# A change to a kernel

A Trainium2 kernel in raw Bass. Each change is traced through the code before it is run; then its result is given, and at the end why.

## The inputs

From the reference program:

~~~python
D_MODEL = 1024
BATCH = 1
SEQ = 256
DEPTH = 1
HG_HEADS = 4
HG_KDIM = 128
HG_VDIM = 128
HG_F = HG_HEADS * HG_KDIM
HG_V = HG_HEADS * HG_VDIM
HG_CHUNK = 64
MLA_HEADS = 8
MLA_NOPE = 64
MLA_ROPE = 32
MLA_VDIM = 64
MLA_QK = MLA_NOPE + MLA_ROPE
MLA_Q_RANK = 256
MLA_KV_RANK = 128
ATTN_BLOCK = 128
ROPE_THETA = 10000.0
N_GROUPS = 8
EXPERTS_PER_GROUP = 8
N_EXPERTS = N_GROUPS * EXPERTS_PER_GROUP
TOP_K = 2
D_EXPERT = 256
MOE_BLOCK = 128
PLE_DIM = 256
EPS = 1e-6
IN_WIDTHS = (HG_F, HG_F, HG_F, HG_V, HG_V, MLA_Q_RANK, MLA_KV_RANK, MLA_ROPE, D_MODEL, D_MODEL)
D_IN = HG_F * 3 + HG_V * 2 + MLA_Q_RANK + MLA_KV_RANK + MLA_ROPE + 2 * D_MODEL
GRID_W = 64
CTX_LEN = 256
CONV_W = 1024
CONV_K = 3
N_HEADS = 16
HEAD_DIM = 64
ATTN_W = N_HEADS * HEAD_DIM
WIN_ROWS_MAX = 8
WIN_COLS = 16
ROPE_BASE = 10000.0
N_BRANCH = 2
IN_SIZES = [CONV_W] * 4 + [ATTN_W] * 4 + [D_MODEL] * N_BRANCH
IN_COLS = sum(IN_SIZES)
K_OFF = 4 * CONV_W + ATTN_W
V_END = 4 * CONV_W + 3 * ATTN_W
def setup_inputs(seed=0):
    out = dict(first_inputs(seed))
    for name, value in second_inputs(seed + 1).items():
        if name != "x":
            out[name + "_2"] = value
    return out
def setup_inputs(seed=0):
    import zlib
    import numpy as np
    out = dict(_drawn_inputs(seed))
    spreads = {}
    factors = {'mla_qa_norm': 3.095,
     'mla_kva_norm': 3.132,
     'q_norm': 4.651,
     'k_norm': 4.314,
     'b_rg': 13.382,
     'b_re': 24.449,
     'conv_b_2': 8.0,
     'rpb_2': 31.596,
     'hg_lb': 3.985,
     'ln_ple': 4.85,
     'b_mod_2': 3.412,
     'post_g_2': 3.894}
    for name, (base, spread) in spreads.items():
        noise = np.random.default_rng([zlib.crc32(name.encode()), seed]).standard_normal(out[name].shape)
        drawn = base * np.exp(spread * noise) if base else spread * noise
        out[name] = __import__('jax').numpy.asarray(drawn.astype(out[name].dtype))
    for name, factor in factors.items():
        out[name] = (out[name] * factor).astype(out[name].dtype)
    return out
~~~

## The kernel

This version passes the check below. Parts that the changes do not touch are left out, as marked.

~~~python
from contextlib import ExitStack
import numpy as np
import concourse.bass as bass
from concourse import mybir
F32 = mybir.dt.float32
I32 = mybir.dt.int32
U8 = mybir.dt.uint8
ALU = mybir.AluOpType
ACT = mybir.ActivationFunctionType
AX_X = mybir.AxisListType.X
P = 128
T = 256
TT = T // P
D = 1024
DK = D // P
EPS = 1e-6
# ... lines 17 to 21 left out
NG, EPG = 8, 8
FE = 256
SLOT = 64
# ... lines 25 to 28 left out
GW, ROWS, WIN = 64, 4, 16
C_B, C_C, C_X, C_ZA, C_Q, C_K, C_V, C_ZB, C_GA, C_GB = [1024 * i for i in range(10)]
TOEP = (2 * GW - 1) * ROWS
# ... lines 32 to 35 left out
VEC_ROWS, _at = {}, 0
for _name, _n in (("pre_g_2", 8), ("b_mod_2", 16), ("conv_w_2", 24), ("conv_b_2", 8), ("c_2", 8), ("c_ctx_2", 8),
                  ("ln_mix", 8), ("ln_ple", 8), ("mla_qa_norm", 2), ("mla_kva_norm", 1), ("hg_lb", 16)):
    VEC_ROWS[_name] = (_at, _n)
# ... lines 40 to 47 left out
def constants():
# ... lines 49 to 63 left out
    half = HD // 2
# ... lines 65 to 92 left out
def build(nc, a, out):
    with ExitStack() as ctx:
        sems = {}
        def S(name):
            if name not in sems:
                sems[name] = ctx.enter_context(nc.semaphore(name))
            return sems[name]
        def sb(name, shape, dt=F32):
            return ctx.enter_context(nc.sbuf_tensor(name, shape, dt))
        ring = sb("ring", [P, RING, 2048])
        X = sb("X", [P, TT, D])
        HN = sb("HN", [P, TT, D])
# ... lines 105 to 107 left out
        VROW = sb("VROW", [P, P])
# ... lines 109 to 113 left out
        LNM = sb("LNM", [P, DK])
        PG = sb("PG", [P, D])
# ... lines 116 to 140 left out
        def const(name):
            at, n = CONST_COLS[name]
            return CST[:, at:at + n]
        def vec(name, k=0, n=1):
            at = VEC_ROWS[name][0] + k
            return VEC[:, at:at + n]
        def over(ap, *shape):
            return ap.to_broadcast([P] + list(shape))
        ident = const("ident")
# ... lines 150 to 184 left out
        MRW = area(M0 + 11840, 2, 256)
        E0 = 6144
        SEL = area(E0, TT, P)
        XG = area(E0 + 256, DK, SLOT)
        STR = area(E0 + 768, T)
# ... lines 190 to 192 left out
        YY = area(E0 + 2560, 512)
# ... lines 194 to 197 left out
        GA = area(E0 + 12304, DK, T)
# ... lines 199 to 213 left out
        YF = area(E0 + 10256, TT, D)
# ... lines 215 to 220 left out
        NHALF = small(32)
        ss = {n: small(2) for n in ("x", "hm", "ctx", "ple", "two", "y")}
        rs = {n: small(2) for n in ss}
        SSL, RSL = small(4), small(4)
        SS2, SSY = small(TT, 4), small(TT, 4)
# ... lines 226 to 235 left out
        WT = small(TT, 8)
# ... lines 237 to 241 left out
        B = [ctx.enter_context(nc.psum_tensor(f"bank{i}", [P, 512], F32)) for i in range(8)]
# ... lines 243 to 246 left out
        results = []
        def fill(src, name, feature=True, ncols=256):
# ... lines 249 to 296 left out
        of = {}
# ... lines 298 to 304 left out
        emptied, _n = {}, {"dve": 0, "act": 0}
# ... lines 306 to 311 left out
        def wait_result(eng, i):
            n, v = ready_sem(i)
            eng.wait_ge(S(n), v)
        bank_no = [2 + n % 2 if r[0] in ("gate", "kc", "vc") else n % 4 for n, r in enumerate(results)]
        def bank_of(i):
            return B[bank_no[i]]
        def bank_before(i):
            return max((j for j in range(i) if bank_no[j] == bank_no[i]), default=None)
        PAIRS = EPG // 2
# ... lines 321 to 353 left out
        def slot_view(f):
            _, k, n = fills[f]
            return ring[:, slot_of(f), 0:k * n].rearrange("p (k n) -> p k n", k=k)
        EARLY, SMALL = 16 * 12, 16 * 11
        NORMS = ["x", "lat", "ctx", "qk", "o", "hm", "ple", "two", "y"]
        NORMED = [n for n in NORMS if n not in ("ple", "y")]
        TURNS = ["x", "ctx", "hm", "ple", "two"]
        def nth(tag, seq=NORMS):
            return seq.index(tag) + 1
# ... lines 363 to 384 stand in the diff
                        sp.wait_ge(S("res_a"), last_result[f - RING] + 1)
                    sp.dma_start(slot_view(f), fills[f][0]).then_inc(S(f"arr_a{slot_of(f)}"), 16)
            stream_a()
            def expert_dma(j, g, extra=False):
                kind, e, half = moe_order[j]
                dst = expert_slot(j, extra)
                arrived = S("arr_extra") if extra else S(f"arr_m{moe_slot(j)}")
                if kind == "down":
                    src = a["w2"][0, bass.ds(g * EPG + e, 1), :, :].rearrange("o (c p) n -> p (o c) n", p=P)
                    sp.dma_start(dst.rearrange("p (c n) -> p c n", c=2), src).then_inc(arrived, 16)
                else:
                    name = ("w1", "w3")[half]
                    src = a[name][0, bass.ds(g * EPG + e, 1), :, :].rearrange("o (p k) n -> p (o k) n", p=P)
                    sp.dma_start(dst.rearrange("p (k n) -> p k n", k=DK), src).then_inc(arrived, 16)
            for j in (4, 5, 6, 0, 1, 2, 3, 7, 8, 9, 10, 12, 13, 11):
                if j in EXTRA or j < MRING - RING:
                    sp.wait_ge(S("merged"), 4)
                else:
                    sp.wait_ge(S("res_a"), last_result[NA - MRING + j] + 1)
                expert_dma(j, 0, extra=j in EXTRA)
            for j in range(MRING + len(EXTRA), NM):
                sp.wait_ge(S("moe_used"), j - MRING + 1)
                expert_dma(j, 0)
            sp.wait_ge(S("table"), 1)
            rounds = sp.value_load(RT[0:1, 0:1], min_val=4, max_val=ROUNDS)
            with sp.Fori(0, rounds - 1) as r:
                g = sp.value_load(RT[0:1, bass.ds(r + 2, 1)], min_val=0, max_val=NG - 1)
                for j in range(NM):
                    sp.wait_ge(S("moe_used"), r * NM + (NM + j - MRING + 1))
                    expert_dma(j, g)
            used = sp.value_load(RT[0:1, 14:15], min_val=4 * NM - RING, max_val=ROUNDS * NM)
            for f in range(NA, NA + NC_):
                if f - NA < RING:
                    sp.wait_ge(S("moe_used"), used + (f - NA + 1))
                else:
# ... lines 420 to 428 stand in the diff
            else:
                pe.wait_ge(S(f"arr_c{slot_of(f)}"), 16 * ((f - NA) // RING + 1))
        @block.tensor
        def _(pe):
            def wait_bank(i):
                if bank_before(i) is not None:
                    e, n = emptied[bank_before(i)]
                    pe.wait_ge(S("emptied_" + e), n)
            def product(i, act, first=None, parts=(0, 1)):
                name, f, c0, feature, n = results[i]
                if first is None and 0 in parts:
# ... lines 440 to 442 left out
                w, bank = slot_view(f), bank_of(i)
# ... lines 444 to 454 left out
            def products(name, act):
                for i in of[name]:
                    product(i, act)
            def turn_rows(src, first_bank=4):
                for k in range(DK):
                    for t in range(TT):
                        mm = pe.transpose(B[first_bank + k // 2][:, (k % 2) * T + t * P:(k % 2) * T + t * P + P], src(k, t), ident)
                    if k % 2 == 1:
                        mm.then_inc(S("turned"), 1)
            def cols(tile):
                return lambda k, t: tile[:, t, k * P:k * P + P]
            pe.wait_ge(S("early_in"), EARLY)
            pe.wait_ge(S("early_in"), EARLY)
            pe.transpose(B[0][:, 0:NVEC], VROW[0:NVEC, :], ident[0:NVEC, 0:NVEC]).then_inc(S("vec_ps"), 1)
            pe.wait_ge(S("normed"), nth("x", NORMED))
            turn_rows(cols(HN))
            pe.wait_ge(S("hT_dve"), 4)
            pe.wait_ge(S("hT_act"), 4)
# ... lines 473 to 475 left out
            pe.wait_ge(S("normed"), nth("lat", NORMED))
# ... lines 477 to 486 left out
            def modulation(i):
                wait_bank(i)
                wait_slot(pe, results[i][1])
# ... lines 490 to 495 left out
            def modulation_sum(u):
                pe.wait_ge(S("emptied_act"), emptied[of["mod"][u]][1])
                row = MRW[:, u % 2, :]
# ... lines 499 to 517 left out
            pe.wait_ge(S("normed"), nth("qk", NORMED))
# ... lines 519 to 554 left out
            for i in range(of["gate"][0] - 4, of["gate"][0]):
                pe.wait_ge(S("emptied_" + emptied[i][0]), emptied[i][1])
# ... lines 557 to 563 left out
            pe.wait_ge(S("normed"), nth("ctx", NORMED))
# ... lines 565 to 605 left out
            pe.wait_ge(S("normed"), nth("o", NORMED))
# ... lines 607 to 615 left out
            pe.wait_ge(S("emptied_dve"), emptied[of["out"][-1]][1])
# ... lines 617 to 638 left out
            products("pp", PTR)
            def slot_in(j, r):
# ... lines 641 to 643 left out
                        pe.wait_ge(S("arr_extra"), 16 * len(EXTRA))
                    else:
                        pe.wait_ge(S(f"arr_m{n}"), slot_after[j])
                else:
# ... lines 648 to 670 stand in the diff
                        pe.wait_ge(S("hid"), at(PAIRS, p - 1))
                    js = [moe_index[("up", 2 * p + e, 0)] for e in range(2)]
                    for j in js:
                        slot_in(j, r)
                        slot_in(j + 1, r)
                    for k in range(DK):
                        for e in range(2):
                            pair = expert_pair(js[e], isinstance(r, int) and js[e] in EXTRA)
                            w = pair.rearrange("p w (k n) -> p w k n", k=DK)[:, :, k, :]
                            mm = pe.matmul(bank[e * SLOT:e * SLOT + SLOT, :].rearrange("p (w n) -> p w n", w=2),
                                           XG[:, k, :], w, start=(k == 0), stop=(k == DK - 1))
                            if k == DK - 1:
                                mm.then_inc(S("moe_used"), 2)
                def turn_hidden(p):
                    pe.wait_ge(S("hid"), at(PAIRS, p + 1))
                    for c in range(2):
                        mm = pe.transpose(B[6 + p % 2][:, c * P:c * P + P], HHR[:, p % 2, c * P:c * P + P], ident)
                    mm.then_inc(S("hht_ps"), 1)
                def down(p):
                    pe.wait_ge(S("hht"), at(PAIRS, p + 1))
                    for e in range(2):
# ... lines 692 to 694 left out
                        for c in range(2):
                            for half in range(2):
                                mm = pe.matmul(B[5][half * SLOT:half * SLOT + SLOT, :],
                                               HHT[:, p % 2, c, e * SLOT:e * SLOT + SLOT], w[:, c, half * 512:half * 512 + 512],
# ... lines 699 to 719 stand in the diff
            with pe.Fori(1, rounds) as r:
                moe_round(r)
            pe.wait_ge(S("moe_x"), rounds + 0)
            turn_rows(cols(X))
            pe.wait_ge(S("pleT_dve"), 4)
            pe.wait_ge(S("pleT_act"), 4)
            for i in of["ple"]:
                product(i, HT, first=True)
            pe.wait_ge(S("normed"), nth("two", NORMED))
            turn_rows(cols(HN))
            pe.wait_ge(S("twoT"), 8)
            for name in ("zb", "ga", "gb", "za", "b", "c", "xin"):
                products(name, HT)
            def rotate(m):
                i = (of["q2"] + of["k2"])[m]
                pe.wait_ge(S("emptied_act"), emptied[i][1])
# ... lines 736 to 748 left out
            for i in of["v2"]:
                pe.wait_ge(S("emptied_" + emptied[i][0]), emptied[i][1])
            products("yconv", YA)
            for i in of["yconv"]:
                pe.wait_ge(S("emptied_" + emptied[i][0]), emptied[i][1])
# ... lines 754 to 778 left out
            for u in range(H2):
# ... lines 780 to 783 left out
                for n in (2 * u, 2 * u + 1):
# ... lines 785 to 787 left out
                    for kt in range(4):
                        mm = pe.transpose(B[6 + n % 2][:, kt * P:kt * P + P], PR2[:, n % 4, kt * P:kt * P + P], ident)
                    mm.then_inc(S("na_pT"), 1)
            values2(H2 // 2 - 1)
# ... lines 792 to 798 stand in the diff
                for t in range(TT):
                    ins = nc.scalar.activation(HN[:, t, :], src[:, t, :], ACT.Square, accum_out=ss[tag][:, t:t + 1])
                ins.then_inc(S("sumsq"), 1)
            def turned(tag, done, gain):
                for k in range(4, 8):
                    if k % 2 == 0:
# ... lines 805 to 812 stand in the diff
            act.dma_start(POSI[:], a["positions"].rearrange("o (t p) -> p (o t)", p=P),
                          allow_slow_non_contiguous=True).then_inc(S("small_in"), 16)
            act.dma_start(MSF, a["masks"].rearrange("p a b -> p (a b)"))\
               .then_inc(S("masks_in"), 16)
            act.dma_start(RB[:, 0:8], a["b_rg"][0].partition_broadcast(P)).then_inc(S("small_in"), 16)
            act.dma_start(RB[:, 8:72], a["b_re"][0].partition_broadcast(P)).then_inc(S("small_in"), 16)
            act.dma_start(RW[:, :, 0:8], a["w_rg"][0].rearrange("(p k) n -> p k n", p=P)).then_inc(S("small_in"), 16)
            act.dma_start(RW[:, :, 8:72], a["w_re"][0].rearrange("(p k) n -> p k n", p=P)).then_inc(S("small_in"), 16)
# ... lines 821 to 828 stand in the diff
            act.wait_ge(S("emptied_dve"), emptied[of["ckv"][0]][1])
            for t in range(TT):
                nc.scalar.activation(CQT[:, t, :], CQ[:, t, :], ACT.Square, accum_out=SSL[:, t:t + 1])
            for t in range(TT):
                ins = nc.scalar.activation(CKT[:, t * P:t * P + P], CK[:, t, 0:P], ACT.Square, accum_out=SSL[:, 2 + t:3 + t])
            ins.then_inc(S("sumsq"), 1)
# ... lines 835 to 840 left out
            for n, i in enumerate(of["f"]):
                wait_result(act, i)
                nc.scalar.activation(SF[:, 2 * n:2 * n + 2, :].rearrange("p a t -> p (a t)"), bank_of(i)[:, :],
# ... lines 844 to 847 left out
            ins.then_inc(S("sumsq"), 1)
            for n, i in enumerate(of["ukv"]):
                wait_result(act, i)
                nc.scalar.activation(KV[:, :, 256 * n:256 * n + 256], bank_of(i)[:, :].rearrange("p (t c) -> p t c", t=TT),
                                     ACT.Copy).then_inc(S("emptied_act"), 1)
            for i in range(of["q"][0], of["gate"][0]):
# ... lines 854 to 859 left out
                elif name == "v":
                    nc.scalar.activation(V[:, :, 256 * n:256 * n + 256], bank_of(i)[:, :].rearrange("p (t c) -> p t c", t=TT),
                                         ACT.Copy).then_inc(S("emptied_act"), 1)
# ... lines 863 to 865 left out
                else:
                    if n >= 2:
                        act.wait_ge(S("mod_sum"), n - 1)
                    nc.scalar.activation(MRW[:, n % 2, :], bank_of(i)[:, 0:256], ACT.Copy).then_inc(S("emptied_act"), 1)
                if i == of["mod"][3]:
                    act.wait_ge(S("sumsq"), nth("ctx"))
                    act.wait_ge(S("emptied_dve"), emptied[of["uq"][-1]][1])
                    nc.scalar.activation(SQ[:, 0], QKM[:, 0].rearrange("p t (h d) -> p (t h) d", h=MH), ACT.Square)
                    act.wait_ge(S("km"), 1)
                    nc.scalar.activation(SQ[:, 1], QKM[:, 1].rearrange("p t (h d) -> p (t h) d", h=MH), ACT.Square)\
                      .then_inc(S("sumsq"), 1)
            act.wait_ge(S("fgate"), 1)
            nc.scalar.activation(SF[:, :, :], SF[:, :, :], ACT.Ln).then_inc(S("logf"), 1)
            for h in range(0, MH, 2):
                act.wait_ge(S("qkT_ps"), h + 1)
                nc.scalar.activation(QKT[0:QK, h, :], B[4 + h % 4][0:QK, :], ACT.Copy).then_inc(S("qkT_even"), 1)
# ... lines 882 to 887 left out
            def context_values(n):
                i = of["vc"][n]
                wait_result(act, i)
                nc.scalar.activation(VC[:, :, 256 * n:256 * n + 256], bank_of(i)[:, :].rearrange("p (t c) -> p t c", t=TT),
                                     ACT.Copy).then_inc(S("emptied_act"), 1)
# ... lines 893 to 922 left out
            act.wait_ge(S("emptied_act"), emptied[of["kc"][-1]][1])
            act.dma_start(KC.rearrange("p a t -> p (a t)"), HN[:].rearrange("p a t -> p (a t)")).then_inc(S("kc_in"), 16)
# ... lines 925 to 930 left out
            nc.scalar.activation(OSQ, OO.rearrange("p t h v -> p (t h) v"), ACT.Square).then_inc(S("sumsq"), 1)
# ... lines 932 to 935 left out
            act.wait_ge(S("normed"), nth("o", NORMED))
            act.dma_start(PRAW[:], a["p"][0, 0].rearrange("(t p) d -> p t d", p=P)).then_inc(S("p_in"), 16)
            act.wait_ge(S("kc_in"), 16)
            act.wait_ge(S("emptied_dve"), emptied[of["out"][-1]][1])
            sumsq(X, "hm")
            act.wait_ge(S("small_in"), SMALL)
            turned("hm", "rT_act", lambda k: LNM[:, k:k + 1])
            act.wait_ge(S("pT_ps"), 1)
            nc.scalar.activation(PTR.rearrange("p a t -> p (a t)"), B[6][:, :], ACT.Copy).then_inc(S("pT"), 1)
            def embedding(n):
                i = of["pp"][n]
                wait_result(act, i)
                nc.scalar.activation(PP[:, :, 256 * n:256 * n + 256], bank_of(i)[:, :].rearrange("p (t c) -> p t c", t=TT),
                                     ACT.Copy).then_inc(S("emptied_act"), 1)
# ... lines 950 to 953 left out
            nc.scalar.activation(E2W, DLT, ACT.Exp).then_inc(S("eexp"), 1)
            for n in range(1, 4):
                embedding(n)
# ... lines 957 to 968 stand in the diff
                    act.wait_ge(S("hht_ps"), at(PAIRS, p + 1))
                    nc.scalar.activation(HHT[:, p % 2].rearrange("p c s -> p (c s)"), B[6 + p % 2][:, 0:2 * P], ACT.Copy)\
                      .then_inc(S("hht"), 1)
                act.wait_ge(S("moe_used"), at(NM, NM))
                nc.scalar.activation(YY, B[5][:, :], ACT.Copy).then_inc(S("yy"), 1)
            moe_round(0)
            act.wait_ge(S("table"), 1)
            rounds = act.value_load(RT[0:1, 0:1], min_val=4, max_val=ROUNDS)
            with act.Fori(1, rounds) as r:
                moe_round(r)
            act.wait_ge(S("moe_x"), rounds + 0)
            sumsq(X, "ple")
            turned("ple", "pleT_act", lambda k: vec("ln_ple", k))
            def square_two(n):
                act.wait_ge(S("ple_x"), n + 1)
                for t in range(TT):
                    ins = nc.scalar.activation(HN[:, t, 256 * n:256 * n + 256], X[:, t, 256 * n:256 * n + 256], ACT.Square,
                                               accum_out=SS2[:, t, n:n + 1])
                return ins
            act.wait_ge(S("sumsq"), nth("ple"))
            for n, i in enumerate(of["ple"]):
# ... lines 990 to 992 left out
                if n == 0:
                    act.wait_ge(S("rms"), nth("ple"))
# ... lines 995 to 1000 left out
            square_two(3).then_inc(S("sumsq"), 1)
# ... lines 1002 to 1014 left out
            for n, i in enumerate(of["c"]):
                wait_result(act, i)
                nc.scalar.activation(UC[:, 2 * n:2 * n + 2, 1:T + 1], bank_of(i)[:, :].rearrange("p (a t) -> p a t", a=2),
                                     ACT.Copy).then_inc(S("emptied_act"), 1)
            for m, i in enumerate(of["q2"] + of["k2"]):
# ... lines 1020 to 1022 left out
                nc.scalar.activation(RAW[:, m % 2, :], bank_of(i)[:, :], ACT.Copy).then_inc(S("emptied_act"), 1)
            act.wait_ge(S("conv"), 8)
            for n, i in enumerate(of["v2"]):
                wait_result(act, i)
                nc.scalar.activation(V2[:, :, 256 * n:256 * n + 256], bank_of(i)[:, :].rearrange("p (t c) -> p t c", t=TT),
                                     ACT.Copy).then_inc(S("emptied_act"), 1)
            act.wait_ge(S("roped"), 8)
            def exp2(n):
# ... lines 1031 to 1033 left out
                nc.scalar.activation(PR2[:, n % 4, :], B[2 + n % 4][:, :], ACT.Exp, bias=NMX2[:, n % 4:n % 4 + 1],
                                     accum_out=SUM2[:, n % 4:n % 4 + 1]).then_inc(S("na_p"), 1)
            def turned_weights(n):
# ... lines 1037 to 1041 left out
                nc.scalar.activation(PT2[c % 2][:, e, :, t * P:t * P + P],
                                     B[6 + n % 2][:, :].rearrange("p (k q) -> p k q", k=4), ACT.Copy).then_inc(S("na_pt"), 1)
            exp2(0)
            exp2(1)
            for n in range(H2 * TT):
# ... lines 1047 to 1058 stand in the diff
            x = QKM[:, s].rearrange("p t (h d) -> p (t h) d", h=MH)
            link(ve.tensor_tensor(x, x, over(RSH[:, 16 * s:16 * s + 16].unsqueeze(2), 16, QK), ALU.mult))
            link(ve.tensor_tensor(x, x, over(QKN[:, s:s + 1, :], 16, QK), ALU.mult))
            xr = QKM[:, s].rearrange("p t (h d) -> p t h d", h=MH)
            x1, x2 = xr[:, :, :, NOPE:NOPE + 16], xr[:, :, :, NOPE + 16:QK]
            tm = [tmp[:, j].rearrange("p t (h d) -> p t h d", h=MH) for j in range(4)]
            cs = over(CS.unsqueeze(2), TT, MH, 16)
            sn = over(SN.unsqueeze(2), TT, MH, 16)
# ... lines 1067 to 1073 left out
        def _(pool):
            def power(dst, src, n, tag):
                pool.wait_ge(S("mean_sq"), nth(tag))
                nc.gpsimd.tensor_tensor(dst, src, NHALF[:, 0:n], ALU.pow).then_inc(S("rms"), 1)
            nc.gpsimd.memset(NHALF, -0.5).then_inc(S("nhalf"), 1)
# ... lines 1079 to 1082 left out
            for t in range(TT):
                dst = QKM[:, 1, t].rearrange("p (h d) -> p h d", h=MH)
                if t == 0:
                    pool.wait_ge(S("emptied_act"), emptied[of["ukv"][-1]][1])
                    pool.wait_ge(S("emptied_dve"), emptied[of["ckv"][0]][1])
# ... lines 1088 to 1096 left out
            pool.wait_ge(S("sumsq"), nth("qk"))
            pool.wait_ge(S("rms"), nth("qk"))
# ... lines 1099 to 1139 left out
            pool.wait_ge(S("rms"), nth("hm"))
# ... lines 1141 to 1148 left out
            def bias_dma(n):
                c, t, e = n // 4, n // 2 % 2, n % 2
                src = bass.AP(a["toeplitz"].tensor, ((2 * c + e) * ROWS + 2 * t) * TOEP, [[TOEP, 2], [ROWS, GW], [1, T]])
                pool.dma_start(BT[:, n % 4, :], src).then_inc(S(f"bt{n % 4}"), 16)
            for n in range(4):
                bias_dma(n)
            for n in range(H2 * TT):
# ... lines 1156 to 1158 left out
                nc.gpsimd.tensor_tensor(BM[:, n % 4, :].rearrange("p (r c) -> p c r", r=ROWS),
                                        BT[:, n % 4, :].rearrange("p (c r) -> p c r", r=ROWS),
                                        const("winmask").rearrange("p (c r) -> p c r", r=ROWS), ALU.add)\
                  .then_inc(S("bm"), 1)
# ... lines 1163 to 1169 stand in the diff
            links = [0]
            def link(ins):
                links[0] += 1
                ins.then_inc(S("dve_chain"), 1)
                dve.wait_ge(S("dve_chain"), links[0])
            def mean_sq(tag, n):
                v = ss[tag]
                dve.wait_ge(S("sumsq"), nth(tag))
                V_.tensor_scalar(v, v, 1.0 / n, EPS, ALU.mult, ALU.add).then_inc(S("mean_sq"), 1)
            def normalize(src, tag, dst=None):
                mean_sq(tag, D)
                dve.wait_ge(S("rms"), nth(tag))
                for t in range(TT):
                    o = HN[:, t, :] if dst is None else dst(t)
                    i_ = src[:, t, :] if dst is None else src[:, t, :].rearrange("p (q k) -> p k q", k=DK)
                    ins = V_.tensor_scalar(o, i_, rs[tag][:, t:t + 1], None, ALU.mult)
                ins.then_inc(S("normed"), 1)
            def turned(tag, done, gain, ks=range(4), bias=None, first_bank=4):
                for k in ks:
                    if k % 2 == 0:
                        dve.wait_ge(S("turned"), 4 * nth(tag, TURNS) - 3 + k // 2)
                    src = B[first_bank + k // 2][:, (k % 2) * T:(k % 2) * T + T]
                    if bias is None:
                        V_.tensor_scalar(HT[:, k, :], src, gain(k), None, ALU.mult).then_inc(S(done), 1)
                    else:
                        V_.tensor_scalar(HT[:, k, :], src, gain(k), bias(k), ALU.mult, ALU.add).then_inc(S(done), 1)
            def tiles(i):
                return bank_of(i)[:, :].rearrange("p (t c) -> p t c", t=TT)
            normalize(X, "x")
            dve.wait_ge(S("vec_ps"), 1)
            V_.tensor_copy(VEC[:], B[0][:, 0:NVEC]).then_inc(S("vec"), 1)
            dve.wait_ge(S("vec"), 1)
            at = VEC_ROWS["hg_lb"][0]
# ... lines 1203 to 1208 left out
            V_.tensor_copy(CC[:, :, 1], vec("c_ctx_2", 0, 8)).then_inc(S("cc"), 1)
# ... lines 1210 to 1233 left out
            V_.tensor_copy(CQ[:, :, :], tiles(i)).then_inc(S("emptied_dve"), 1)
            i = of["ckv"][0]
            wait_result(dve, i)
            V_.tensor_copy(CK[:, :, :], tiles(i)[:, :, 0:160]).then_inc(S("emptied_dve"), 1)
            dve.wait_ge(S("sumsq"), nth("lat"))
            V_.tensor_scalar(SSL[:, 0:2], SSL[:, 0:2], 1.0 / QR, EPS, ALU.mult, ALU.add)
            V_.tensor_scalar(SSL[:, 2:4], SSL[:, 2:4], 1.0 / KVR, EPS, ALU.mult, ALU.add).then_inc(S("mean_sq"), 1)
            dve.wait_ge(S("rms"), nth("lat"))
# ... lines 1242 to 1245 left out
            def silu_result(dst, i, sem, n):
                wait_result(dve, i)
                dve.wait_ge(S(sem), n)
                V_.tensor_tensor(dst, dst, bank_of(i)[:, :] if len(dst.shape) == 2 else tiles(i), ALU.mult)\
                  .then_inc(S("emptied_dve"), 1)
# ... lines 1251 to 1256 left out
            V_.tensor_scalar(CKT, B[5][:, 0:T], vec("mla_kva_norm"), None, ALU.mult).then_inc(S("latT"), 1)
            for n, i in enumerate(of["uq"]):
                wait_result(dve, i)
                V_.tensor_copy(QKM[:, 0, :, 256 * n:256 * n + 256], tiles(i)).then_inc(S("emptied_dve"), 1)
# ... lines 1261 to 1263 left out
            dve.wait_ge(S("rms"), nth("ctx"))
# ... lines 1265 to 1268 left out
            dve.wait_ge(S("emptied_act"), emptied[of["f"][-1]][1])
# ... lines 1270 to 1274 left out
            dve.wait_ge(S("sumsq"), nth("qk"))
            link(V_.tensor_reduce(SSH, SQ.rearrange("p s a d -> p (s a) d"), AX_X, ALU.add))
            V_.tensor_scalar(SSH, SSH, 1.0 / QK, EPS, ALU.mult, ALU.add).then_inc(S("mean_sq"), 1)
            dve.wait_ge(S("rms"), nth("qk"))
# ... lines 1279 to 1281 left out
            dve.wait_ge(S("normed"), nth("qk", NORMED))
# ... lines 1283 to 1310 left out
            for h in range(MH):
# ... lines 1312 to 1316 left out
                V_.tensor_tensor(OM[:, :, h * VD:h * VD + VD], B[h % 2][:, 0:TT * VD].rearrange("p (t v) -> p t v", t=TT),
                                 over(RSM[:, h % 2, :].unsqueeze(2), TT, VD), ALU.mult).then_inc(S("mla_o"), 1)
# ... lines 1319 to 1371 left out
            dve.wait_ge(S("sumsq"), nth("o"))
            link(V_.tensor_reduce(SSO, OSQ, AX_X, ALU.add))
            V_.tensor_scalar(SSO, SSO, 1.0 / GK, EPS, ALU.mult, ALU.add).then_inc(S("mean_sq"), 1)
            dve.wait_ge(S("rms"), nth("o"))
# ... lines 1376 to 1383 left out
            dve.wait_ge(S("emptied_act"), emptied[of["gate"][-1]][1])
            for n, i in enumerate(of["yb"]):
                wait_result(dve, i)
                V_.tensor_tensor(pair(8, n), pair(8, n), bank_of(i)[:, :], ALU.mult).then_inc(S("emptied_dve"), 1)
            for n, i in enumerate(of["ya"]):
                wait_result(dve, i)
                V_.tensor_tensor(pair(0, n), pair(0, n), bank_of(i)[:, :], ALU.mult).then_inc(S("emptied_dve"), 1)
                dve.wait_ge(S("emptied_dve"), emptied[i][1])
                V_.tensor_tensor(pair(0, n), pair(0, n), pair(8, n), ALU.add).then_inc(S("merged"), 1)
            for n, i in enumerate(of["out"]):
                wait_result(dve, i)
                xs = X[:, :, 256 * n:256 * n + 256]
                V_.tensor_tensor(xs, xs, tiles(i), ALU.add).then_inc(S("emptied_dve"), 1)
# ... lines 1397 to 1401 left out
            dve.wait_ge(S("rms"), nth("hm"))
# ... lines 1403 to 1415 left out
            V_.tensor_tensor(GEXP, g, over(GMX.unsqueeze(2), TT, 8), ALU.subtract).then_inc(S("gdiff"), 1)
# ... lines 1417 to 1445 left out
            link(V_.scalar_tensor_tensor(out=RK, in0=over(STA.unsqueeze(1), TT, 8), scalar=float(SLOT), in1=RK,
                                         op0=ALU.mult, op1=ALU.add))
            link(V_.tensor_tensor(RK, RK, GOH, ALU.mult))
            link(V_.tensor_reduce(POS, RK, AX_X, ALU.add))
            link(V_.tensor_tensor(TAB, over(ENDS.unsqueeze(1), ROUNDS, 8), over(const("round_id").unsqueeze(2), ROUNDS, 8),
                                  ALU.is_le))
            link(V_.tensor_reduce(TABR, TAB, AX_X, ALU.add))
            link(V_.tensor_scalar(TABR, TABR, float(NG - 1), None, ALU.min))
            V_.tensor_copy(RT[:, 1:1 + ROUNDS], TABR)
            V_.tensor_scalar(RT[:, 14:15], ENDS[:, 7:8], float(NM), float(-RING), ALU.mult, ALU.add)
            V_.tensor_copy(RT[:, 0:1], ENDS[:, 7:8]).then_inc(S("table"), 1)
            dve.wait_ge(S("table"), 1)
            def select():
# ... lines 1459 to 1472 stand in the diff
                    ins = V_.tensor_copy(WPR[rows, :], B[1][rows, 0:EPG].rearrange("p (q e) -> p q e", e=2)[:, :, e])
                ins.then_inc(S("wpr"), 1)
                dve.wait_ge(S("wpr"), at(1, 1))
                for p in range(PAIRS):
# ... lines 1477 to 1482 stand in the diff
                    if p == 0:
                        dve.wait_ge(S("str"), at(1, 1))
                        dve.wait_ge(S("pos_next"), at(1, 1))
                        select()
                dve.wait_ge(S("scat_ps"), at(1, 1))
# ... lines 1488 to 1497 stand in the diff
                moe_round(r)
            mean_sq("ple", D)
            turned("ple", "pleT_dve", lambda k: vec("ln_ple", k))
            for n, i in enumerate(of["ple"]):
                dve.wait_ge(S("emptied_act"), emptied[i][1])
                link(V_.tensor_tensor(SG[:, n % 2], SG[:, n % 2], PP[:, :, 256 * n:256 * n + 256], ALU.mult))
                xs = X[:, :, 256 * n:256 * n + 256]
                V_.tensor_tensor(xs, xs, SG[:, n % 2], ALU.add).then_inc(S("ple_x"), 1)
            dve.wait_ge(S("sumsq"), nth("two"))
            link(V_.tensor_reduce(ss["two"], SS2, AX_X, ALU.add))
            normalize(X, "two")
            turned("two", "twoT", lambda k: ACOL[:, 0, k:k + 1], range(DK), lambda k: MODT[:, k, 0:1])
            for n, i in enumerate(of["zb"]):
# ... lines 1511 to 1517 left out
            for n, i in enumerate(of["b"]):
                wait_result(dve, i)
                dve.wait_ge(S("emptied_dve"), emptied[of["za"][n]][1])
                V_.tensor_tensor(two(YA, n), two(YA, n), bank_of(i)[:, :], ALU.mult).then_inc(S("emptied_dve"), 1)
            for n, i in enumerate(of["xin"]):
                wait_result(dve, i)
                dve.wait_ge(S("emptied_act"), emptied[of["c"][n]][1])
                u = UC[:, 2 * n:2 * n + 2, 1:T + 1]
                V_.tensor_tensor(u, u, bank_of(i)[:, :].rearrange("p (a t) -> p a t", a=2), ALU.mult)\
                  .then_inc(S("emptied_dve"), 1)
            dve.wait_ge(S("emptied_dve"), emptied[of["xin"][-1]][1])
            def conv_chunk(k):
                cv = V2[:, k % 2, 0:T]
                link(V_.tensor_scalar(cv, UC[:, k, 0:T], vec("conv_w_2", k), vec("conv_b_2", k), ALU.mult, ALU.add))
                link(V_.scalar_tensor_tensor(out=cv, in0=UC[:, k, 1:T + 1], scalar=vec("conv_w_2", 8 + k), in1=cv,
                                             op0=ALU.mult, op1=ALU.add))
                link(V_.scalar_tensor_tensor(out=cv, in0=UC[:, k, 2:T + 2], scalar=vec("conv_w_2", 16 + k), in1=cv,
                                             op0=ALU.mult, op1=ALU.add))
# ... lines 1536 to 1553 left out
            for n, i in enumerate(of["yconv"]):
                wait_result(dve, i)
                V_.tensor_tensor(two(GA, n), two(GA, n), bank_of(i)[:, :], ALU.mult).then_inc(S("emptied_dve"), 1)
# ... lines 1557 to 1580 left out
                    na_scale(2 * u + 3)
            na_out(H2 // 2 - 1)
            for n, i in enumerate(of["yattn"]):
                wait_result(dve, i)
# ... lines 1585 to 1603 stand in the diff
          "w_in_2", "conv_w_2", "conv_b_2", "w_out_conv_2", "w_out_attn_2", "w_o_2"]
def kernel(**inputs):
    import concourse.bacc as bacc
    from concourse.bass_utils import run_bass_kernel_spmd
# ... lines 1608 to 1616 left out
    for n, v in arrays.items():
# ... lines 1618 to 1623 left out
~~~

## The check

Each version is built for the chip and then run in the instruction-level simulator with its race detector on. The run must end, and the outputs must be finite and agree with the reference within bounds. A version can fail by a data race, a semaphore race, a deadlock, NaN or inf, wrong values, a read of memory that it has not written, or a refusal by the build. The simulator fills memory that was never written with NaN and refuses most reads of bytes that still belong to an earlier tile.

## Change 1, to the kernel above

~~~diff
--- before.py
+++ after.py
@@ -363,22 +363,9 @@
         block = ctx.enter_context(nc.Block())
         @block.sync
         def _(sp):
-            sp.dma_start(X[:], a["x"][0].rearrange("(t p) d -> p t d", p=P)).then_inc(S("x_in"), 16)
+            for t in range(TT):
+                sp.dma_start(X[:, t, :], a["x"][0, t * P:t * P + P, :]).then_inc(S(f"x_in{t}"), 16)
             sp.dma_start(CST[:], a["consts"]).then_inc(S("early_in"), 16)
-            for name, (row, n) in VEC_ROWS.items():
-                v = a[name]
-                if name == "b_mod_2":
-                    src = v[0, 0:2048].rearrange("(r p) -> r p", p=P)
-                elif name == "conv_w_2":
-                    src = v[0].rearrange("k (r p) -> (k r) p", p=P)
-                elif name == "hg_lb":
-                    src = v.rearrange("d j (r p) -> (d j r) p", p=P)
-                elif name == "c_ctx_2":
-                    src = v.rearrange("(r p) -> r p", p=P)
-                else:
-                    src = v[0].rearrange("(r p) -> r p", p=P)
-                sp.dma_start(VROW[row:row + n, :], src).then_inc(S("early_in"), 16)
-            sp.wait_ge(S("early_in"), EARLY)
             def stream_a():
                 for f in range(NA):
                     if f >= RING:
@@ -420,9 +407,11 @@
                     sp.wait_ge(S("res_c"), last_result[f - RING] - NRA + 1)
                 sp.dma_start(slot_view(f), fills[f][0]).then_inc(S(f"arr_c{slot_of(f)}"), 16)
             for t in range(TT):
-                sp.wait_ge(S("final"), t + 1)
-                sp.dma_start(out[0, t * P:t * P + P, :], HN[:, t, :]).then_inc(S("stored"), 16)
-            sp.wait_ge(S("stored"), 16 * TT)
+                for half in range(2):
+                    sp.wait_ge(S("final"), 2 * t + half + 1)
+                    c = slice(512 * half, 512 * half + 512)
+                    sp.dma_start(out[0, t * P:t * P + P, c], HN[:, t, c]).then_inc(S("stored"), 16)
+            sp.wait_ge(S("stored"), 16 * TT * 2)
         def wait_slot(pe, f):
             if f < NA:
                 pe.wait_ge(S(f"arr_a{slot_of(f)}"), 16 * (f // RING + 1))
@@ -648,23 +637,16 @@
                     pe.wait_ge(S(f"arr_m{n}"), r * slot_sum[n] + (slot_after[j] - missing.get(n, 0)))
             def expert_weights(j, r, k):
                 return expert_slot(j, isinstance(r, int) and j in EXTRA).rearrange("p (k n) -> p k n", k=k)
-            def moe_round(r, first=False):
-                def at(n, k):
-                    return r * n + k
-                pe.wait_ge(S("sel"), at(1, 1))
-                if not first:
-                    pe.wait_ge(S("moe_x"), r)
+            SCATTER = (0, 1, 2, 5)
+            def gather():
                 for k in range(DK):
                     for t in range(TT):
                         mm = pe.matmul(B[0][:, k * SLOT:k * SLOT + SLOT], HN[:, t, k * P:k * P + P], SEL[:, t, 0:SLOT],
                                        start=(t == 0), stop=(t == TT - 1))
                 mm.then_inc(S("gath_ps"), 1)
-                for t in range(TT):
-                    mm = pe.matmul(B[1][:, 0:EPG], SEL[:, t, :], WT[:, t, :], start=(t == 0), stop=(t == TT - 1))
-                for t in range(TT):
-                    mm = pe.transpose(B[2][:, t * P:t * P + P], SEL[:, t, :], ident)
-                mm.then_inc(S("sel_ps"), 1)
-                pe.wait_ge(S("gath"), at(1, 1))
+            def moe_round(r, first=False):
+                def at(n, k):
+                    return r * n + k
                 def up(p):
                     bank = B[3 + p % 2]
                     if p >= 2:
@@ -699,21 +681,37 @@
                                                start=(p == 0 and e == 0 and c == 0),
                                                stop=(p == PAIRS - 1 and e == 1 and c == 1))
                         mm.then_inc(S("moe_used"), 1)
+                pe.wait_ge(S("gath"), at(1, 1))
                 up(0)
+                if not first:
+                    pe.wait_ge(S("moe_x"), r)
+                for t in range(TT):
+                    mm = pe.transpose(B[2][:, t * P:t * P + P], SEL[:, t, :], ident)
+                mm.then_inc(S("str_ps"), 1)
+                for t in range(TT):
+                    mm = pe.matmul(B[1][:, 0:EPG], SEL[:, t, :], WT[:, t, :], start=(t == 0), stop=(t == TT - 1))
+                mm.then_inc(S("sel_ps"), 1)
                 for p in range(PAIRS):
+                    if p + 2 == PAIRS:
+                        pe.wait_ge(S("sel"), at(1, 2))
+                        gather()
                     if p + 1 < PAIRS:
                         up(p + 1)
                     turn_hidden(p)
                     down(p)
                 pe.wait_ge(S("yy"), at(1, 1))
+                pe.wait_ge(S("gath"), at(1, 2))
                 for t in range(TT):
                     for half in range(2):
                         rows = slice(half * SLOT, half * SLOT + SLOT)
-                        mm = pe.matmul(B[2 * t + half][:, :], STR[rows, t * P:t * P + P], YY[rows, :], start=True, stop=True)
+                        mm = pe.matmul(B[SCATTER[2 * t + half]][:, :], STR[rows, t * P:t * P + P], YY[rows, :],
+                                       start=True, stop=True)
                 mm.then_inc(S("scat_ps"), 1)
             for i in range(NRA - 4, NRA):
                 pe.wait_ge(S("emptied_" + emptied[i][0]), emptied[i][1])
             pe.wait_ge(S("normed"), nth("hm", NORMED))
+            pe.wait_ge(S("sel"), 1)
+            gather()
             moe_round(0, first=True)
             pe.wait_ge(S("table"), 1)
             rounds = pe.value_load(RT[0:1, 0:1], min_val=4, max_val=ROUNDS)
@@ -792,7 +790,15 @@
             pe.wait_ge(S("na_o"), H2 // 2)
             products("yattn", HT)
             pe.wait_ge(S("merged2"), 4)
-            products("wo", GA)
+            for t in range(TT):
+                for n, i in enumerate(of["wo"]):
+                    _, f, _, _, _ = results[i]
+                    if t == 0:
+                        wait_slot(pe, f)
+                    for k in range(DK):
+                        mm = pe.matmul(B[4 * t + n][:, 0:256], GA[:, k, t * P:t * P + P], slot_view(f)[:, k, :],
+                                       start=(k == 0), stop=(k == DK - 1))
+                    mm.then_inc(S("wo_ps"), 1)
         @block.scalar
         def _(act):
             def sumsq(src, tag):
@@ -805,8 +811,25 @@
                         act.wait_ge(S("turned"), 4 * nth(tag, TURNS) - 3 + k // 2)
                     nc.scalar.activation(HT[:, k, :], B[4 + k // 2][:, (k % 2) * T:(k % 2) * T + T], ACT.Copy,
                                          scale=gain(k)).then_inc(S(done), 1)
-            act.wait_ge(S("x_in"), 16)
-            sumsq(X, "x")
+            for name, (row, n) in VEC_ROWS.items():
+                v = a[name]
+                if name == "b_mod_2":
+                    src = v[0, 0:2048].rearrange("(r p) -> r p", p=P)
+                elif name == "conv_w_2":
+                    src = v[0].rearrange("k (r p) -> (k r) p", p=P)
+                elif name == "hg_lb":
+                    src = v.rearrange("d j (r p) -> (d j r) p", p=P)
+                elif name == "c_ctx_2":
+                    src = v.rearrange("(r p) -> r p", p=P)
+                else:
+                    src = v[0].rearrange("(r p) -> r p", p=P)
+                act.dma_start(VROW[row:row + n, :], src).then_inc(S("early_in"), 16)
+            for t in range(TT):
+                act.wait_ge(S(f"x_in{t}"), 16)
+                ins = nc.scalar.activation(HN[:, t, :], X[:, t, :], ACT.Square, accum_out=ss["x"][:, t:t + 1])
+            ins.then_inc(S("sumsq"), 1)
+            act.wait_ge(S("vec"), 1)
+            turned("x", "hT_act", lambda k: vec("ln_mix", k))
             act.dma_start(QKN[:, 0, :], a["q_norm"][0].partition_broadcast(P)).then_inc(S("small_in"), 16)
             act.dma_start(QKN[:, 1, :], a["k_norm"][0].partition_broadcast(P)).then_inc(S("small_in"), 16)
             act.dma_start(ONB[:], a["hg_onorm"][0].partition_broadcast(P)).then_inc(S("small_in"), 16)
@@ -821,8 +844,6 @@
             act.dma_start(LNM[:], a["ln_moe"][0].rearrange("(p k) -> p k", p=P)).then_inc(S("small_in"), 16)
             act.dma_start(PG[:], a["post_g_2"][0].partition_broadcast(P)).then_inc(S("small_in"), 16)
             act.dma_start(BGT[:], a["b_mod_2"][0, 2048:3072].partition_broadcast(P)).then_inc(S("small_in"), 16)
-            act.wait_ge(S("vec"), 1)
-            turned("x", "hT_act", lambda k: vec("ln_mix", k))
             act.dma_start(HN[:], a["ctx_2"][0].rearrange("(t p) d -> p t d", p=P)).then_inc(S("ctx_in"), 16)
             act.wait_ge(S("cc"), 1)
             nc.scalar.activation(CSG, CC[:, :, 0:2], ACT.Sigmoid).then_inc(S("sig_c"), 1)
@@ -957,12 +978,12 @@
             def moe_round(r):
                 def at(n, k):
                     return r * n + k
-                act.wait_ge(S("sel_ps"), at(1, 1))
-                nc.scalar.activation(STR, B[2][:, 0:T], ACT.Copy).then_inc(S("str"), 1)
                 def sigmoid(p):
                     act.wait_ge(S("moe_used"), at(NM, moe_index[("up", 2 * p + 1, 1)] + 1))
                     nc.scalar.activation(SGM[:, p % 2], B[3 + p % 2][:, 0:FE], ACT.Sigmoid).then_inc(S("moe_sig"), 1)
                 sigmoid(0)
+                act.wait_ge(S("str_ps"), at(1, 1))
+                nc.scalar.activation(STR, B[2][:, 0:T], ACT.Copy).then_inc(S("str"), 1)
                 for p in range(PAIRS):
                     if p + 1 < PAIRS:
                         sigmoid(p + 1)
@@ -1047,12 +1068,11 @@
                 if n + 2 < H2 * TT:
                     exp2(n + 2)
                 turned_weights(n)
-            for n, i in enumerate(of["wo"]):
-                act.wait_ge(S("emptied_dve"), emptied[i][1])
-                for t in range(TT):
-                    ins = nc.scalar.activation(HN[:, t, 256 * n:256 * n + 256], bank_of(i)[:, t * 256:t * 256 + 256], ACT.Square,
-                                               accum_out=SSY[:, t, n:n + 1])
-            ins.then_inc(S("sumsq"), 1)
+            for t in range(TT):
+                for n in range(4):
+                    act.wait_ge(S("y_gain"), 4 * t + n + 1)
+                    nc.scalar.activation(HN[:, t, 256 * n:256 * n + 256], B[4 * t + n][:, 0:256], ACT.Square,
+                                         accum_out=SSY[:, t, n:n + 1]).then_inc(S("y_sq"), 1)
         M_TMP_K = area(M0, 4, TT, MH * 16)
         M_TMP_Q = area(M0 + 6720, 4, TT, MH * 16)
         def norm_rope(ve, link, s, tmp):
@@ -1163,7 +1183,9 @@
                 pool.wait_ge(S("bm"), n + 1)
                 if n + 4 < H2 * TT:
                     bias_dma(n + 4)
-            power(rs["y"], ss["y"], 2, "y")
+            for t in range(TT):
+                pool.wait_ge(S("y_ms"), t + 1)
+                nc.gpsimd.tensor_tensor(rs["y"][:, t:t + 1], ss["y"][:, t:t + 1], NHALF[:, 0:1], ALU.pow).then_inc(S("y_rms"), 1)
         @block.vector
         def _(dve):
             V_ = nc.vector
@@ -1459,14 +1481,14 @@
                 for t in range(TT):
                     ins = V_.tensor_scalar(SEL[:, t, :], const("iota_slot"), POS[:, t:t + 1], None, ALU.is_equal)
                 ins.then_inc(S("sel"), 1)
+            def gathered():
+                V_.tensor_tensor(XG, B[0][:, :].rearrange("p (k s) -> p k s", k=DK), over(LNM[:].unsqueeze(2), DK, SLOT),
+                                 ALU.mult).then_inc(S("gath"), 1)
             def moe_round(r):
                 def at(n, k):
                     return r * n + k
                 dve.wait_ge(S("sel"), at(1, 1))
                 V_.tensor_scalar(POS, POS, float(SLOT), None, ALU.subtract).then_inc(S("pos_next"), 1)
-                dve.wait_ge(S("gath_ps"), at(1, 1))
-                V_.tensor_tensor(XG, B[0][:, :].rearrange("p (k s) -> p k s", k=DK), over(LNM[:].unsqueeze(2), DK, SLOT),
-                                 ALU.mult).then_inc(S("gath"), 1)
                 dve.wait_ge(S("sel_ps"), at(1, 1))
                 for e in range(2):
                     rows = slice(e * SLOT, e * SLOT + SLOT)
@@ -1477,6 +1499,9 @@
                     bank = B[3 + p % 2]
                     dve.wait_ge(S("moe_sig"), at(PAIRS, p + 1))
                     V_.tensor_tensor(SGM[:, p % 2], SGM[:, p % 2], bank[:, 0:FE], ALU.mult).then_inc(S("moe_silu"), 1)
+                    if p == PAIRS - 1:
+                        dve.wait_ge(S("gath_ps"), at(1, 2))
+                        gathered()
                     dve.wait_ge(S("moe_silu"), at(PAIRS, p + 1))
                     V_.scalar_tensor_tensor(out=HHR[:, p % 2], in0=bank[:, FE:2 * FE], scalar=WPR[:, p:p + 1],
                                             in1=SGM[:, p % 2], op0=ALU.mult, op1=ALU.mult).then_inc(S("hid"), 1)
@@ -1488,10 +1513,12 @@
                 for t in range(TT):
                     for half in range(2):
                         xs = X[:, t, half * 512:half * 512 + 512]
-                        ins = V_.tensor_tensor(xs, xs, B[2 * t + half][:, :], ALU.add)
+                        ins = V_.tensor_tensor(xs, xs, B[(0, 1, 2, 5)[2 * t + half]][:, :], ALU.add)
                 ins.then_inc(S("moe_x"), 1)
                 dve.wait_ge(S("moe_x"), at(1, 1))
             select()
+            dve.wait_ge(S("gath_ps"), 1)
+            gathered()
             moe_round(0)
             rounds = dve.value_load(RT[0:1, 0:1], min_val=4, max_val=ROUNDS)
             with dve.Fori(1, rounds) as r:
@@ -1585,19 +1612,32 @@
                 V_.tensor_tensor(two(GB, n), two(GB, n), bank_of(i)[:, :], ALU.mult).then_inc(S("emptied_dve"), 1)
                 dve.wait_ge(S("emptied_dve"), emptied[i][1])
                 V_.tensor_tensor(two(GA, n), two(GA, n), two(GB, n), ALU.add).then_inc(S("merged2"), 1)
-            for n, i in enumerate(of["wo"]):
-                wait_result(dve, i)
-                V_.tensor_tensor(YF[:, :, 256 * n:256 * n + 256], tiles(i),
-                                 over(PG[:, 256 * n:256 * n + 256].unsqueeze(1), TT, 256), ALU.mult)\
-                  .then_inc(S("emptied_dve"), 1)
-            dve.wait_ge(S("sumsq"), nth("y"))
-            link(V_.tensor_reduce(ss["y"], SSY, AX_X, ALU.add))
-            mean_sq("y", D)
-            dve.wait_ge(S("emptied_dve"), emptied[of["wo"][-1]][1])
-            dve.wait_ge(S("rms"), nth("y"))
-            for t in range(TT):
-                V_.scalar_tensor_tensor(out=HN[:, t, :], in0=YF[:, t, :], scalar=rs["y"][:, t:t + 1], in1=X[:, t, :],
+            def out_gain(t, n):
+                dve.wait_ge(S("wo_ps"), 4 * t + n + 1)
+                V_.tensor_tensor(YF[:, t, 256 * n:256 * n + 256], B[4 * t + n][:, 0:256], PG[:, 256 * n:256 * n + 256],
+                                 ALU.mult).then_inc(S("y_gain"), 1)
+            def out_norm(t):
+                dve.wait_ge(S("y_sq"), 4 * t + 4)
+                link(V_.tensor_reduce(ss["y"][:, t:t + 1], SSY[:, t, :], AX_X, ALU.add))
+                V_.tensor_scalar(ss["y"][:, t:t + 1], ss["y"][:, t:t + 1], 1.0 / D, EPS, ALU.mult, ALU.add)\
+                  .then_inc(S("y_ms"), 1)
+            def out_final(t, half):
+                dve.wait_ge(S("y_gain"), 4 * t + 2 * half + 2)
+                dve.wait_ge(S("y_rms"), t + 1)
+                c = slice(512 * half, 512 * half + 512)
+                V_.scalar_tensor_tensor(out=HN[:, t, c], in0=YF[:, t, c], scalar=rs["y"][:, t:t + 1], in1=X[:, t, c],
                                         op0=ALU.mult, op1=ALU.add).then_inc(S("final"), 1)
+            for n in range(4):
+                out_gain(0, n)
+            out_norm(0)
+            out_gain(1, 0)
+            for half in range(2):
+                out_final(0, half)
+            for n in range(1, 4):
+                out_gain(1, n)
+            out_norm(1)
+            for half in range(2):
+                out_final(1, half)
 _NAMES = ["x", "p", "positions", "ln_mix", "w_in", "hg_lb", "hg_onorm", "w_oA", "mla_qa_norm", "mla_kva_norm", "w_uq",
           "w_ukv", "q_norm", "k_norm", "w_oB", "w_out", "ln_moe", "w_rg", "b_rg", "w_re", "b_re", "w1", "w3", "w2",
           "ln_ple", "w_ple_gate", "w_ple_proj", "c_2", "ctx_2", "c_ctx_2", "w_mod_2", "b_mod_2", "pre_g_2", "post_g_2",
~~~

### Trace

1. Hunks in order.
   - SP: the `X` load is split per t onto `x_in0`/`x_in1`; the eleven `VROW` loads and SP's `early_in` wait leave SP.
   - SP end: four half-row stores on `final` 1..4; `stored` 64.
   - PE MoE: `gather()` is split out (B0) and runs one round ahead; new `str_ps`; scatter goes to banks 0,1,2,5.
   - PE end: `wo` goes into `B[4*t+n]` with `wo_ps`.
   - ACT start: it issues the `VROW` loads, and `turned("x")` precedes the small loads.
   - ACT MoE: `sigmoid(0)` precedes the `STR` copy.
   - ACT, Pool and DVE end: per-t chain over `y_gain`, `y_sq`, `y_ms`, `y_rms`, `final`.
   - DVE MoE: `gathered()` moves to p == 3 and to before round 0.

2. Does `early_in` still reach its wait? CST on SP gives 16 and eleven rows on ACT give 176; 192 = `16 * 12`. PE waits for the full total, so increments from two queues cannot satisfy it early. The Trainium skill's DMA page warns about partial counts on a shared semaphore; the printed wait takes the whole count.

3. Is `X` complete before use? ACT waits `x_in0`, squares t=0, then waits `x_in1` and squares t=1; `sumsq` comes on the last. DVE's `normalize(X, "x")` waits `sumsq`, so it follows both loads. ScalarE's queue is strict FIFO, so the first square into HN is covered as well. No remaining printed line waits on plain `x_in`.

4. Can the moved `turned("x")` on ACT block its own suppliers? It needs `vec` and `turned` 3 and 4. `vec` comes from DVE after `normalize` and `vec_ps`; PE gives `vec_ps` on `early_in`, whose `VROW` loads ACT has already issued. `turned` needs `normed`, which needs `sumsq` and Pool's `rms`. None of these printed lines waits on `small_in`. Pool's first lines (1079 to 1082) are left out. The small loads still number eleven: QKN twice, ONB, POSI, RB twice, RW twice, LNM, PG, BGT. The ctx load into HN still follows `turned("x")`, whose last wait is 4, so every transpose has read HN.

5. MoE counts, first trip. DVE `select()` gives sel 1. PE waits the last four `emptied`, `normed` and sel 1, gathers into B0, gath_ps 1. DVE `gathered()` gives gath 1. In round 0 PE waits gath 1, does `up(0)` into B3, transposes into B2 (str_ps 1), and writes B1 (sel_ps 1). DVE subtracts POS (pos_next 1), takes B1 into WPR, handles p=0, waits str 1, selects (sel 2). PE at p=2 waits sel 2, gathers (gath_ps 2), then does `up(3)`. DVE at p=3 waits gath_ps 2 and gives gath 2. PE waits gath 2 before scatter. For round r=3: gath 4 at entry, moe_x 3, sel 5 at p=2, gath 5 at the end. The last round makes one surplus XG, which nothing reads; the following stage waits moe_x.

6. Is there a cycle? PE's p=2 gather needs `select()` at DVE p=0, which needs `str`; ACT gives it after `sigmoid(0)`, which needs only `up(0)`. PE issues the `str_ps` transposes right after `up(0)` and moe_x r, and moe_x r belongs to the previous round. DVE p=3 needs ACT's `sigmoid(3)`, which needs `up(3)`; the gather before it has no wait on DVE p=3. ACT at p=2 waits `hht_ps` after `sigmoid(3)`; PE's `turn_hidden(2)` needs hid 3, from DVE p=2. Everything advances.

7. Can `gathered()` overwrite XG while `up(3)` reads it? DVE has passed `moe_sig` `at(PAIRS, 4)`, and `sigmoid(3)` waited for the increment on `up(3)`'s final matmuls. XG is free.

8. Can SEL be overwritten under a reader? Three readers exist: the gather (DVE waited its gath_ps), the WT product (`sel_ps`) and the transposes (`str`). All precede `select()` at p=0, so the SEL of round r+1 is written only after the readers of round r.

9. Banks across rounds. `up(0)` of the next round enters B3 before moe_x. The old scatter list held bank 3, the new `SCATTER = (0, 1, 2, 5)` does not, and DVE reads the same tuple. B3's previous readers at p=2 ended before hid 3, which `turn_hidden(2)` waited for. B0: the gather at p=2 follows moe_x r; the scatter follows `gath` `at(1, 2)`, after DVE read B0. B1: its WPR copies precede hid. B2: ACT's `STR` copy precedes `yy` on a FIFO engine, and PE waits `yy`. B5: `yy` covers its copy, and the next `down(0)` follows moe_x. Gather's B0 groups are opened and closed one after another and share no bank with B5's open accumulation.

10. SGM and STR. Early `sigmoid(0)` rewrites SGM 0 after `up(0)` of that round, which PE issued after waiting for all hid of the previous round; DVE's SGM reads are finished. STR is rewritten after `str_ps`, issued behind the previous scatter on PE, whose matmuls complete in program order.

11. The `wo` banks: all eight are written with no bank wait beyond the neighbours. Are they empty? `merged2` 4 follows each yattn `emptied`, and yattn uses `n % 4`, so B0..B3 are read out. B2..B7 of attention: ACT's `na_p` and `na_pt` work feeds the values behind `na_o`, which PE waits for in full. The left-out lines of `values2` and `na_out` complete that chain.

12. Are the four `wo` fills resident together? t=1 rereads all four slots. They are the last fills, and only a later fill could replace them. This needs RING at least 4; its definition is left out. It also decides whether any SP fill waits on a `res_c` that `wo` no longer gives.

13. End chain. DVE gains t=0 give y_gain 1..4; ACT squares each after its count, so DVE and ACT never read one bank together. y_sq 4 releases the reduce, linked before the scale; y_ms 1, Pool power, y_rms 1. DVE issues gain (1,0) meanwhile, count 5. Finals for t=0 write HN after y_sq 4, so ACT's scratch there is finished. Then gains 6..8, y_sq 8, y_ms 2, y_rms 2, finals 3 and 4. SP waits 1,2,3,4 and stores disjoint halves.

14. Operands: Pool's `pow` uses SBUF columns `[P, 1]`; PSUM is read only by DVE and ACT, with one PSUM input each. PG is `[P, 256]`, matching the bank slice. YF ends at E0+12304, where GA begins, so PE's `wo` reads are not touched. Removed `sumsq`, `mean_sq` and `rms` for "y" were the last entries of NORMS, and their waits went with them.

15. Weighing: no fault is established. The riskiest access is the early `up(0)` into B3 before moe_x, closed by `SCATTER = (0, 1, 2, 5)` together with `turn_hidden`'s hid wait. Remaining doubt sits in left-out lines: RING and the start of Pool. The forecast is that the version passes.

Verdict before the run: it passes the check (chance of passing: 85 in 100).

### Result

The version passed the check. It also gave the right result on a Trainium2 chip.

## Why change 1 passed

A near version failed with a semaphore race:

~~~text
SemaphoreRace: Activation (I-3604) waits for semaphore $100 x_in >= 16, which can be met by SP (I-52) (incremented it to 16) and also by SP (I-53) (incremented it to 32): on hardware the wait may pass after either.
~~~

From that version to this one:

~~~diff
--- before.py
+++ after.py
@@ -365,5 +365,5 @@
         def _(sp):
             for t in range(TT):
-                sp.dma_start(X[:, t, :], a["x"][0, t * P:t * P + P, :]).then_inc(S("x_in"), 16)
+                sp.dma_start(X[:, t, :], a["x"][0, t * P:t * P + P, :]).then_inc(S(f"x_in{t}"), 16)
             sp.dma_start(CST[:], a["consts"]).then_inc(S("early_in"), 16)
             def stream_a():
@@ -826,5 +826,5 @@
                 act.dma_start(VROW[row:row + n, :], src).then_inc(S("early_in"), 16)
             for t in range(TT):
-                act.wait_ge(S("x_in"), 16 * t + 16)
+                act.wait_ge(S(f"x_in{t}"), 16)
                 ins = nc.scalar.activation(HN[:, t, :], X[:, t, :], ACT.Square, accum_out=ss["x"][:, t:t + 1])
             ins.then_inc(S("sumsq"), 1)
~~~

The easiest break is the split `X` load. SP issues two DMAs back to back, and ACT starts squaring after the first. What keeps it right is one semaphore per load: `.then_inc(S(f"x_in{t}"), 16)` with `act.wait_ge(S(f"x_in{t}"), 16)`. Each wait then has one DMA that can meet it.

The near version put both loads on `x_in` and waited `16 * t + 16`. Its message says that ACT's I-3604, waiting for 16, can be met by SP's I-52 or by I-53. That wait is the t=0 one, since t=1 waits for 32. The rule comes from the message. The Trainium skill's DMA page gives the mechanism: the SDMA engines finish independently, so increments of two in-flight DMAs can together reach 16 while part of the first is still missing. ACT could then square stale `X`.

`early_in` is also shared, but PE waits for `EARLY`, which is 16 * 12 = 192. That is every increment of CST and the eleven `VROW` loads, so no partial count passes.

The MoE gather running ahead holds by `sel`, `gath_ps` and `gath` counts. The early `up(0)` holds because `SCATTER = (0, 1, 2, 5)` leaves B3 free.

The trace in hindsight. The forecast was right. Step 3 covers the place that mattered and quotes both waits, but does not say why `x_in0` and `x_in1` must be separate semaphores. Step 2 states the partial-count hazard only for `early_in`, and step 15 ranks B3 above it.

Step 14 is false in "PG is `[P, 256]`": the code has `PG = sb("PG", [P, D])`, 1024 columns, and only the operand slice is 256 wide.

Steps 4, 11 and 12 rested on left-out lines: Pool's start, the attention banks and RING. The passing run and the right chip result settle that none of them broke this version.

To carry over. When one DMA is split into several in flight and a consumer starts after the first, check that each partial wait has its own semaphore; a shared one is safe only when the wait takes the full total, or when each increment that the wait does not count is ordered after the wait or after the increments that it counts.
